# A change to a kernel

A Trainium2 kernel in raw Bass. Each change is traced through the code before it is run; then its result is given, and at the end why.

## The inputs

From the reference program:

~~~python
D_MODEL = 1024
BATCH = 1
SEQ = 512
DEPTH = 1
DEC_BATCH = 8
DEC_SEQ = 1
PAST_LEN = 4096
PAGE_SIZE = 128
CHUNK = 128
A_HEADS = 8
A_HEAD_DIM = D_MODEL // A_HEADS
A_WIDTH = A_HEADS * A_HEAD_DIM
B_HEAD_DIM = 64
B_HEADS = D_MODEL // B_HEAD_DIM
B_WIDTH = B_HEADS * B_HEAD_DIM
W_LORA = 64
A_LORA = 64
G_LORA = 128
SHIFT_WIDTH = 3 * B_WIDTH + W_LORA + A_LORA + G_LORA
OFF_U = 0
OFF_V = A_WIDTH
OFF_SHIFT = 2 * A_WIDTH
OFF_GATE_A = OFF_SHIFT + SHIFT_WIDTH
OFF_GATE_B = OFF_GATE_A + D_MODEL
IN_COLS = OFF_GATE_B + D_MODEL
N_GROUPS = 4
EXPERTS_PER_GROUP = 8
N_EXPERTS = N_GROUPS * EXPERTS_PER_GROUP
TOP_K = 2
D_EXPERT = 256
RMS_EPS = 1e-6
LN_EPS = 1e-5
GN_EPS = 64e-5
kernel_name = 'hybrid_sgu_rwkv7_hmoe_step'
~~~

The reference program's inputs, by name, type and shape:

~~~text
x_prompt: float32 [1, 512, 1024]
x_sample: float32 [8, 1, 1024]
state_wkv: float32 [1, 8, 16, 64, 64]
state_shift: float32 [1, 8, 3328]
norm_mix_w: float32 [1, 1024]
w_in: float32 [1, 1024, 7424]
sgu_ln_w: float32 [1, 8, 128]
sgu_ln_b: float32 [1, 8, 128]
sgu_w_s: float32 [1, 8, 128, 128]
sgu_b: float32 [1, 8, 128]
rwkv_mu: float32 [1, 3328]
w_lora_up: float32 [1, 64, 1024]
w_bias: float32 [1, 1024]
a_lora_up: float32 [1, 64, 1024]
a_bias: float32 [1, 1024]
g_lora_up: float32 [1, 128, 1024]
k_k: float32 [1, 1024]
k_a: float32 [1, 1024]
r_k: float32 [1, 16, 64]
lnx_w: float32 [1, 16, 64]
lnx_b: float32 [1, 16, 64]
proj_a: float32 [1, 1024, 1024]
proj_b: float32 [1, 1024, 1024]
w_out: float32 [1, 1024, 1024]
norm_ffn_w: float32 [1, 1024]
router_group: float32 [1, 1024, 4]
router_group_bias: float32 [1, 4]
router_expert: float32 [1, 1024, 32]
router_expert_bias: float32 [1, 32]
moe_w_gate: float32 [1, 32, 1024, 256]
moe_w_up: float32 [1, 32, 1024, 256]
moe_w_down: float32 [1, 32, 256, 1024]
norm_final_w: float32 [1024]
~~~

## The kernel

This version passes the check below. Parts that the changes do not touch are left out, as marked.

~~~python
import math
from collections import namedtuple
from contextlib import ExitStack
import concourse.bass as bass
from concourse import mybir
F32 = mybir.dt.float32
I32 = mybir.dt.int32
ALU = mybir.AluOpType
ACT = mybir.ActivationFunctionType
AX = mybir.AxisListType
P = 128
D = 1024
NK = D // P
TP = 512
TS = 8
T = TP + TS
TH = T // 2
NT = TP // P
# ... lines 19 to 31 left out
NE = 32
# ... lines 33 to 36 left out
SLOTS = 7
SPARE = 26 % SLOTS
DOWNS = 8
SPARE_D = NE % DOWNS
EXTRA = 2 * T // CAP
DECAY = -math.exp(-0.5)
RMS_EPS, LN_EPS, GN_EPS = 1e-6, 1e-5, 64e-5
# ... lines 44 to 51 left out
GATES_AHEAD = [("gate", 0), ("gate", 1)] + [(kind, n + 2 * (kind == "gate")) for n in range(NP - 2) for kind in ("branch", "gate")] \
    + [("branch", NP - 2), ("branch", NP - 1)]
class Steps:
    def __init__(self, eng, sem, base=0):
        self.eng, self.sem, self.n, self.base = eng, sem, 0, base
    def did(self, ins):
        ins.then_inc(self.sem, 1)
        self.n += 1
# ... lines 60 to 63 left out
def rsqrt(eng, step, y, x, t):
    bits = y.bitcast(I32)
    step.did(eng.tensor_scalar(bits, x.bitcast(I32), -0.5, float(0x5f3759df), ALU.mult, ALU.add))
    step.wait()
    for _ in range(3):
        step.did(eng.tensor_tensor(t, y, y, ALU.mult))
        step.wait()
        step.did(eng.scalar_tensor_tensor(out=t, in0=t, scalar=-0.5, in1=x, op0=ALU.mult, op1=ALU.mult))
        step.wait()
        step.did(eng.scalar_tensor_tensor(out=y, in0=t, scalar=1.5, in1=y, op0=ALU.add, op1=ALU.mult))
        step.wait()
# ... lines 75 to 79 left out
    start, rows = VEC[name]
# ... lines 81 to 83 left out
    def sem(name):
        sems.append(nc.alloc_semaphore(name))
        return sems[-1]
# ... lines 87 to 95 left out
        step.did(eng.affine_select(out=view, in_=view, compare_op=op, fill=fill, base=base,
                                   pattern=pattern, channel_multiplier=cm))
# ... lines 98 to 110 left out
    for half in range(2):
        rows = m.causal[HD * half:HD * (half + 1), :]
# ... lines 113 to 123 left out
    for half in range(2):
# ... lines 125 to 132 left out
    step.did(eng.scalar_tensor_tensor(out=out, in0=diff[:, :], scalar=mu, in1=cols[:, 1:T + 1],
                                      op0=ALU.mult, op1=ALU.add))
# ... lines 135 to 138 left out
    first = m.cum[own, pair, 0:CH]
# ... lines 140 to 175 left out
    def do(ins):
        step.did(ins)
        step.wait()
# ... lines 179 to 187 left out
def product(eng, bank, w, x, first=True, last=True):
# ... lines 189 to 194 left out
def rkv_blocks(m, w, s):
    low, high = w[:, s % SETS, 0:NK // 2, :], w[:, s % SETS, NK // 2:NK, :]
    half = NK // 2 * P
# ... lines 198 to 208 left out
def phase_inputs(nc, m, a):
    ctx, sb, ps, sem = open_phase(nc)
    with ctx:
        w = sb("rk_w", [P, SETS, NK, 2 * P])
        lw = m.sv[:, :, :].rearrange("p n c -> p (n c)")[:, 0:2 * P].rearrange("p (e c) -> p e c", e=2)
        cols = [[sb(f"rk_cols{n}{e}", [P, T + 1]) for e in range(2)] for n in range(2)]
        before = [sb(f"rk_before{e}", [P, T]) for e in range(2)]
# ... lines 216 to 223 left out
        rstd = sb("x_rstd", [P, NT + 1])
        half = sb("x_half", [P, NT + 1])
        x_tile = [m.wide[1][0:P, j * D:(j + 1) * D] for j in range(NT)] + [m.wide[2][0:TS, 0:D]]
        sq = m.wide[2][:, D:2 * D]
        rows = m.k_flat[:, 0:P]
# ... lines 229 to 256 left out
        s_pi, s_ex, s_norm_used, s_first = (sem("f_" + n) for n in ("pi", "ex", "norm_used", "first"))
# ... lines 258 to 340 left out
        def _(eng):
            def turn_x(at, j):
# ... lines 343 to 347 left out
                for h in range(2):
                    if at >= 2:
                        eng.wait_ge(s_xe, 2 * (at - 2) + h + 1)
                    for k in range(4):
                        kk = 4 * h + k
# ... lines 353 to 447 left out
        def _(eng):
# ... lines 449 to 495 left out
            def decays(p):
                eng.wait_ge(s_tw, p + 1)
                out = at_pair(m.cum, p).rearrange("p (c t) -> p c t", t=CH + 1)[:, :, 1:CH + 1]
                eng.activation(out, tw[:, 0:TP].rearrange("p (c t) -> p c t", t=CH), ACT.Identity, scale=DECAY / 2,
                               bias=decay[:, 0:1]).then_inc(s_decay, 1)
                eng.activation(m.lw_sample[:, p, :], tw[:, TP:T], ACT.Identity, scale=DECAY / 2, bias=decay[:, 0:1])\
                   .then_inc(s_decay, 1)
            def rate(p):
                eng.wait_ge(s_za_read, p + 1)
                eng.activation(at_pair(m.k, p), ta[p % 2][:, :], ACT.Identity, scale=m.half_bias[:, 2, p:p + 1],
                               bias=key[:, 2, p:p + 1]).then_inc(s_rate, 1)
# ... lines 507 to 521 left out
            def shifted(s, e):
                c = at_row(s % 3, s // 3 * 2 + e)
                mu, src = vec(m, "rwkv_mu")[:, c:c + 1], cols[s % 2][e]
# ... lines 525 to 571 left out
        def _(eng):
            def root(first, last):
                at = slice(first, last)
                eng.wait_ge(s_sq, last)
                eng.tensor_scalar(ms[:, at], ms[:, at], 1.0 / D, RMS_EPS, ALU.mult, ALU.add).then_inc(s_ms, 1)
                eng.wait_ge(s_ms, 2 if first else 1)
                rsqrt(eng, Steps(eng, s_rstd, RSQRT_STEPS if first else 0), rstd[:, at], ms[:, at], half[:, at])
            def columns(at, j):
                n = P if j < NT else TS
                for h in range(2):
                    eng.wait_ge(s_xt, 2 * at + h + 1)
                    w = vec(m, "norm_mix_w")[:, 4 * h:4 * h + 4].unsqueeze(2).to_broadcast([P, 4, n])
                    src = psx[2 * (at % 2) + h][:, 0:4 * n].rearrange("p (k t) -> p k t", t=n)
# ... lines 585 to 696 left out
            def scaled(p):
                eng.wait_ge(s_rn, p + 1)
                eng.scalar_tensor_tensor(out=at_pair(m.kk, p), in0=at_pair(m.kk, p), scalar=key[:, 0, p:p + 1],
                                         in1=at_pair(m.bonus, p), op0=ALU.mult, op1=ALU.mult)
                eng.scalar_tensor_tensor(out=at_pair(m.br, p), in0=at_pair(m.br, p), scalar=key[:, 1, p:p + 1],
                                         in1=at_pair(m.bonus, p), op0=ALU.mult, op1=ALU.mult).then_inc(s_norm_used, 1)
# ... lines 703 to 767 left out
def phase_chunks(nc, m, a):
    ctx, sb, ps, sem = open_phase(nc)
    with ctx:
# ... lines 771 to 782 left out
        bank = [[m.psv[:, 0], m.psv[:, 1], ps("ck_b02", [P, 512]), ps("ck_b03", [P, 512])],
                [ps(f"ck_b1{n}", [P, 512]) for n in range(4)]]
        s_step, s_zero, s_px, s_pi, s_ar, s_bk, s_fin, s_sto, s_out = \
# ... lines 786 to 801 left out
        def b64(ap, at=0):
# ... lines 803 to 972 left out
        def _(eng):
# ... lines 974 to 990 left out
            for c in range(NC):
# ... lines 992 to 994 left out
                for g in range(G):
                    if c:
                        eng.wait_ge(s_st[g], c)
                        eng.wait_ge(s_y[g], c)
                        eng.activation(wv[lo, grp(g), 0, :], st[lo, grp(g), :], ACT.Copy).then_inc(s_s0[g], 1)
                for g in range(G):
                    eng.wait_ge(s_tk[g], c + 1)
                    eng.activation(bkt[:, grp(g), :], b4(bank[g][2]), ACT.Copy).then_inc(s_bkt[g], 1)
                eng.wait_ge(s_tb[1], c + 1)
                eng.activation(wv[hi, grp(1), 0, :], b64(bank[1][3])[hi], ACT.Copy).then_inc(s_v_e[1], 1)
                eng.activation(wv[lo, grp(1), 1, :], b64(bank[1][3])[lo], ACT.Copy).then_inc(s_v_e[1], 1)
                for lv in range(NL):
                    if lv < NL - 1:
                        for g in range(G):
                            eng.wait_ge(s_z[g], c * (NL - 1) + lv + 1)
                            eng.activation(Z[:, grp(g), :], b64(bank[g][2]), ACT.Copy).then_inc(s_z_e[g], 1)
                    if lv == 2:
                        for g in range(G):
                            eng.wait_ge(s_rhs[g], c + 1)
                            eng.activation(rh[:, grp(g), :], b64(bank[g][0]), ACT.Copy).then_inc(s_rh_e[g], 1)
                    for g in range(G):
                        eng.wait_ge(s_x[g], c * NL + lv + 1)
                        eng.activation(X[:, grp(g), :], b64(bank[g][3]), ACT.Copy).then_inc(s_x_e[g], 1)
                    if lv == 0 and c + 1 < NC:
                        exponentials(c + 1)
                    if lv == 3:
                        for g in range(G):
                            eng.wait_ge(s_ry[g], c + 1)
                            eng.activation(m.r[:, grp(g), tokens(c)], b64(bank[g][0], GP * HD), ACT.Copy).then_inc(s_rh_e[g], 1)
                for g in range(G):
                    eng.wait_ge(s_u[g], c + 1)
                    eng.activation(wv[lo, grp(g), 0, :], b64(bank[g][2])[lo], ACT.Copy).then_inc(s_u_e[g], 1)
            for g in range(G):
                eng.wait_ge(s_fin, g + 1)
                eng.activation(sto[:, grp(g), :], b4(bank[g][2])[0:HD], ACT.Copy).then_inc(s_sto, 1)
# ... lines 1030 to 1142 left out
        def _(eng):
# ... lines 1144 to 1146 left out
            eng.dma_start(a["new_shift_prompt"][0, 0].rearrange("(c p) -> c p", p=P), sh[0:NSH, 0, :]).then_inc(s_out, 16)
            eng.dma_start(a["new_shift_sample"][0, 0:2].rearrange("t (c p) -> (t c) p", p=P), sh[NSH:3 * NSH, 0, :]).then_inc(s_out, 16)
            for n in range(1, 3):
                eng.dma_start(a["new_shift_sample"][0, 3 * n - 1:3 * n + 2].rearrange("t (c p) -> (t c) p", p=P), sh[:, n, :])\
                   .then_inc(s_out, 16)
# ... lines 1152 to 1154 left out
            eng.wait_ge(s_out, 64)
def phase_gating(nc, m, a):
    ctx, sb, ps, sem = open_phase(nc)
    with ctx:
# ... lines 1159 to 1168 left out
        rstd = sb("uv_rstd", [P, NT + 1])
# ... lines 1170 to 1180 left out
        kept = ps("uv_kept", [P, 512])
        (s_row, s_bias, s_xf, s_gv, s_gu, s_t, s_t1, s_sum, s_mv, s_ln, s_rs, s_vn, s_sp, s_ya, s_step, s_zero, s_eps, s_cv,
         s_ws, s_piece, s_pool) = \
            (sem("u_" + n) for n in ("row", "bias", "xf", "gv", "gu", "t", "t1", "sum", "mv", "ln", "rs", "vn", "sp", "ya", "step",
# ... lines 1185 to 1197 left out
        def _(eng):
            for t, src in ((lnw, a["sgu_ln_w"]), (lnb, a["sgu_ln_b"])):
                eng.dma_start(t[:, :], row(src)).then_inc(s_row, 16)
# ... lines 1201 to 1290 left out
        def _(eng):
            def root(h):
                eng.wait_ge(s_eps, 1)
                eng.wait_ge(s_mv, h + 1)
                eng.activation(lnv[:, :], mv[:, :, 1], ACT.Ln, bias=eps[:, 0:1]).then_inc(s_ln, 1)
                eng.wait_ge(s_ln, h + 1)
                eng.activation(rstd[:, :], lnv[:, :], ACT.Exp, scale=-0.5).then_inc(s_rs, 1)
            for h in range(NP + 1):
# ... lines 1299 to 1302 left out
                eng.activation(tile_a(h)[:, late], bank_x[:, 0:TH], ACT.Copy).then_inc(s_t1, 1)
# ... lines 1304 to 1314 left out
            def do(ins):
                step.did(ins)
                step.wait()
# ... lines 1318 to 1427 left out
def load_set(eng, m, a, i):
    kind, pair = GATES_AHEAD[i]
    stage_b, proj = pair >= NP // 2, kind == "branch"
    src = (a["proj_b"] if stage_b else a["proj_a"]) if proj else a["w_in"]
    first = (0 if proj else OFF_GB if stage_b else OFF_GA) + pair % (NP // 2) * 2 * P
    eng.dma_start(m.w_set[:, i % SETS], w_cols(src, slice(first, first + 2 * P))).then_inc(m.s_set[i % SETS], 16)
def phase_merge(nc, m, a):
    ctx, sb, ps, sem = open_phase(nc)
    with ctx:
        og = sb("mg_og", [P, 3, T])
        ogs = sb("mg_ogs", [P, NP, TS])
        sq = sb("mg_sq", [P, TP])
# ... lines 1440 to 1451 left out
        (s_t1, s_sum, s_xg, s_xp, s_g, s_mul, s_mg, s_ws, s_m, s_yc, s_sq, s_v, s_var, s_l, s_og, s_ogs, s_ln, s_rs,
         s_yb, s_step, s_rows) = \
            (sem("m_" + n) for n in ("t1", "sum", "xg", "xp", "g", "mul", "mg", "ws", "m", "yc", "sq", "v", "var", "l",
# ... lines 1455 to 1457 left out
        y_sample = m.r[:, :, TP:T]
# ... lines 1459 to 1479 left out
        def _(eng):
            eng.dma_start(m.gf[:, :], a["norm_ffn_w"].partition_broadcast(P).rearrange("p l d -> p (l d)")).then_inc(m.s_rt, 16)
            for name, cols in (("group", slice(0, NG)), ("expert", slice(NG, NG + NE))):
                eng.dma_start(m.rt[:, :, cols], a["router_" + name][0].rearrange("(k p) c -> p k c", p=P)).then_inc(m.s_rt, 16)
# ... lines 1484 to 1501 left out
        def _(eng):
# ... lines 1503 to 1515 left out
            def variance(p):
# ... lines 1517 to 1519 left out
                eng.matmul(psn[1][:, :], m.headones[:, :], sq[:, :], start=True, stop=True).then_inc(s_v, 1)
# ... lines 1521 to 1524 left out
            def sample_mean():
                eng.wait_ge(s_ysr, 1)
                eng.matmul(by_pair(means), m.headones[:, :], y_sample, start=True, stop=True).then_inc(s_ms, 1)
# ... lines 1528 to 1531 left out
            for i in range(1, n_sets):
# ... lines 1533 to 1536 left out
                if i > 1:
# ... lines 1538 to 1545 left out
                    if i == 2:
                        eng.wait_ge(s_rows, 2)
                    if i == NP + 2:
                        eng.wait_ge(s_rows, 6)
# ... lines 1550 to 1559 left out
                if i == 2:
                    eng.wait_ge(s_rows, 3)
                if i == NP + 2:
                    eng.wait_ge(s_rows, 7)
# ... lines 1564 to 1576 left out
                if i == 2:
                    eng.wait_ge(s_rows, 4)
                if i == NP + 2:
                    eng.wait_ge(s_rows, 8)
# ... lines 1581 to 1589 left out
        def _(eng):
            def inverse_root(p):
# ... lines 1592 to 1597 left out
                eng.activation(var[:, p % 2, :], var[:, p % 2, :], ACT.Exp, scale=-0.5).then_inc(s_rs, 1)
                if p == 2:
                    eng.wait_ge(s_lns, 1)
                    eng.activation(vars_[:, :, :], vars_[:, :, :], ACT.Exp, scale=-0.5).then_inc(s_rss, 1)
            for i in range(1, n_sets):
# ... lines 1603 to 1610 left out
                eng.activation(dst[:, 0, late], bank_x[:, 0:TH], ACT.Copy).then_inc(s_t1, 1)
                if p < NP:
# ... lines 1613 to 1615 left out
                    eng.activation(sq[:, :], m.r[:, p, 0:TP], ACT.Square).then_inc(s_sq, 1)
                if 1 <= p < NP:
                    inverse_root(p - 1)
                if p < NP:
# ... lines 1620 to 1622 left out
                    eng.activation(split(og[:, p % 3, :]), halves(psl), ACT.Copy).then_inc(s_og, 1)
                    eng.wait_ge(s_og, p + 1)
                    eng.activation(ogs[:, p, :], og[:, p % 3, TP:T], ACT.Copy).then_inc(s_ogs, 1)
                if p == NP - 1:
                    inverse_root(p)
                if p == 1:
                    eng.wait_ge(s_ycs, 1)
                    eng.activation(sqs[:, :, :], y_sample, ACT.Square).then_inc(s_sqs, 1)
                if kind == "gate":
                    eng.wait_ge(m.s_prod, 7 * i - 4)
                    eng.activation(dst[:, 0, early], bank_x[:, 0:TH], ACT.Sigmoid).then_inc(s_xg, 1)
                    eng.wait_ge(s_sum, 5 * i - 1)
                    eng.activation(dst[:, 0, late], dst[:, 0, late], ACT.Sigmoid).then_inc(s_g, 1)
                    eng.wait_ge(s_sum, 5 * i)
                    eng.activation(dst[:, 1, :], dst[:, 1, :], ACT.Sigmoid).then_inc(s_g, 1)
        @block.vector
        def _(eng):
            step = Steps(eng, s_step)
            def do(ins):
                step.did(ins)
                step.wait()
# ... lines 1644 to 1653 left out
            def scaled(p):
                y = m.r[:, p, 0:TP]
                eng.wait_ge(s_rs, p + 1)
                step.did(eng.scalar_tensor_tensor(out=y, in0=y, scalar=math.sqrt(HD), in1=var[:, p % 2, :],
                                                  op0=ALU.mult, op1=ALU.mult))
# ... lines 1659 to 1692 left out
            def first_sum(x):
                eng.tensor_tensor(x.s1, x.a21, x.a22, ALU.add).then_inc(s_rows, 1)
            def second_sum(x, done):
                eng.wait_ge(s_rows, done + 1)
                eng.tensor_tensor(x.s2, x.s1, x.a11, ALU.subtract).then_inc(s_rows, 1)
            def third_sum(x, done):
                eng.wait_ge(s_rows, done + 2)
                eng.tensor_tensor(x.s3, x.a11, x.a21, ALU.subtract).then_inc(s_rows, 1)
            def fourth_sum(x, done):
                eng.wait_ge(s_rows, done + 2)
                eng.tensor_tensor(x.s4, x.a12, x.s2, ALU.subtract).then_inc(s_rows, 1)
            def u2(i):
                dst = tiles_of(i)
                eng.wait_ge(s_t1, i)
                eng.wait_ge(m.s_prod, 7 * i - 5)
                eng.tensor_tensor(dst[:, 1, early], bank_y[:, 0:TH], dst[:, 0, late], ALU.add).then_inc(s_sum, 1)
            def u3(i):
                dst = tiles_of(i)
                eng.wait_ge(m.s_prod, 7 * i - 3)
                eng.tensor_tensor(dst[:, 1, late], bank_y[:, 0:TH], dst[:, 0, late], ALU.add).then_inc(s_sum, 1)
            def c22(i):
                dst = tiles_of(i)
                eng.wait_ge(m.s_prod, 7 * i - 2)
                eng.wait_ge(s_sum, 5 * i - 3)
                eng.tensor_tensor(dst[:, 1, late], bank_w[:, 0:TH], dst[:, 1, late], ALU.add).then_inc(s_sum, 1)
            def c21(i):
                dst = tiles_of(i)
                eng.wait_ge(m.s_prod, 7 * i - 1)
                eng.tensor_tensor(dst[:, 0, late], bank_y[:, 0:TH], dst[:, 0, late], ALU.add).then_inc(s_sum, 1)
            def c12(i):
                dst = tiles_of(i)
                eng.wait_ge(m.s_prod, 7 * i)
                eng.wait_ge(s_sum, 5 * i - 4)
                eng.tensor_tensor(dst[:, 1, early], bank_w[:, 0:TH], dst[:, 1, early], ALU.add).then_inc(s_sum, 1)
            def c11(i):
                q, dst = GATES_AHEAD[i][1], tiles_of(i)
# ... lines 1729 to 1731 left out
                eng.tensor_tensor(dst[:, 0, early], bank_x[:, 0:TH], g[:, q % 3, 0, early], ALU.mult).then_inc(s_xp, 1)
            def weighted(i):
                q, dst = GATES_AHEAD[i][1], tiles_of(i)
# ... lines 1735 to 1738 left out
                eng.tensor_tensor(dst[:, 1, :], dst[:, 1, :], g[:, q % 3, 1, :], ALU.mult).then_inc(s_mul, 1)
            def merged(i):
                q, dst = GATES_AHEAD[i][1], tiles_of(i)
                if q >= NP // 2:
# ... lines 1743 to 1746 left out
                    eng.tensor_tensor(m.mg[:, at:at + 2, :], dst[:, :, :], m.mg[:, at:at + 2, :], ALU.add).then_inc(s_mg, 1)
            for i in range(1, n_sets):
# ... lines 1749 to 1779 left out
                if 1 <= p < NP:
                    scaled(p - 1)
# ... lines 1782 to 1806 left out
        def _(eng):
            state_update(eng, m, Steps(eng, s_state), NP - 1)
            for i in range(2, n_sets):
                eng.wait_ge(m.s_set[i % SETS], 16 * (i // SETS) + 16)
# ... lines 1811 to 1819 stand in the diff
def load_down(eng, m, a, x, expert):
    eng.dma_start(m.wd[x][:, :, :], a["moe_w_down"][0, bass.ds(expert, 1)].rearrange("a (k p) c -> p (a k) c", p=P))\
       .then_inc(m.s_down[x], 16)
# ... lines 1823 to 1826 left out
def phase_tail(nc, m, a):
    ctx, sb, ps, sem = open_phase(nc)
    NTT = NT + 1
    NL = NG + NE
    with ctx:
        w_hi = m.w_hi
# ... lines 1833 to 1838 left out
        rstd = sb("tl_rstd", [P, NTT])
        half = sb("tl_half", [P, NTT])
# ... lines 1841 to 1844 left out
        nth = sb("ro_nth", [P, EXTRA])
# ... lines 1846 to 1871 left out
        lists_in = sb("ro_lists_in", [P, 4 * NTT * NE])
        picked = sb("ro_picked", [P, 2, P])
# ... lines 1874 to 1879 stand in the diff
        psC = ps("tl_psC", [P, 2, 512])
        psr, psl = psC[:, 0, :], psC[:, 1, :]
        pso = (psA, psB)
        psg = (psA[:, 0, :], psA[:, 1, :])
        psd = (psB[:, 0, :], psB[:, 1, :])
# ... lines 1885 to 1891 left out
        w_parts = (m.w_out_lo, w_hi[:, :].rearrange("p (k c) -> p k c", c=D))
# ... lines 1893 to 1907 left out
        as_slot = lambda flat: flat.rearrange("p (n k f) -> p n k f", n=2, f=DE)
        m.wgu += [as_slot(m.w_lo[:, :]), as_slot(m.mg_flat[:, 0:2 * NK * DE]), as_slot(w_hi[:, :])]
        m.wd += [x2w[:, 0:2, :], x2w[:, 2:4, :], xnT_all[:, :].rearrange("p (k c) -> p k c", c=D), m.wd_last]
# ... lines 1911 to 1919 stand in the diff
        s_keep = [sem(f"o_keep{j}") for j in range(NTT)]
        (s_w, s_o, s_os, s_lo, s_x2, s_sq, s_ms, s_xn, s_t1, s_t2, s_ts, s_te, s_te2, s_tes, s_r, s_lg, s_rts, s_zero,
         s_step) = (sem("o_" + n) for n in ("w", "o", "os", "lo", "x2", "sq", "ms", "xn", "t1", "t2", "ts", "te", "te2",
# ... lines 1923 to 1927 left out
        s_y = [sem(f"e_y{n}") for n in range(2)]
        (s_list, s_list_x, s_t, s_xgT, s_gu, s_sg, s_h, s_ht, s_hte, s_down, s_yo, s_now, s_gate, s_gu_free, s_d_free) = \
# ... lines 1930 to 1944 stand in the diff
        def passes(eng):
            eng.wait_ge(s_passes, 1)
            return eng.value_load(m.passes[0:1, 0:1], min_val=1, max_val=EXTRA)
        @code.sync
        def _(eng):
# ... lines 1950 to 1952 left out
            for x in range(4):
                load_gate_up(eng, m, a, x, x)
# ... lines 1955 to 1962 left out
            load_gate_up(eng, m, a, 4, 4)
            eng.wait_ge(s_o, NT)
            load_gate_up(eng, m, a, 5, 5)
            load_gate_up(eng, m, a, 6, 6)
# ... lines 1967 to 1970 left out
                eng.wait_ge(s_keep[j], 16)
            eng.wait_ge(s_xn, NTT)
# ... lines 1973 to 1979 stand in the diff
            n = passes(eng)
# ... lines 1981 to 1987 stand in the diff
            eng.wait_ge(s_down, 30)
# ... lines 1989 to 2007 stand in the diff
            eng.iota(pr[:, :], [[-1, NE]], base=NE, channel_multiplier=0, allow_small_or_imprecise_dtypes=True).then_inc(s_io, 1)
            eng.iota(nth[:, :], [[1, EXTRA]], base=0, channel_multiplier=0, allow_small_or_imprecise_dtypes=True).then_inc(s_io, 1)
# ... lines 2010 to 2014 left out
            for t in (oh, rk, top, logits, member, pg):
                eng.memset(t[tuple([slice(None)] * len(t.shape))], 0.0).then_inc(s_io, 1)
# ... lines 2017 to 2024 left out
            def scatter_block(k):
                eng.wait_ge(s_yo, k + 1)
# ... lines 2027 to 2047 left out
            with eng.Fori(0, n) as q:
# ... lines 2049 to 2054 left out
                eng.wait_ge(s_yo, q + (NE + 1))
# ... lines 2056 to 2059 left out
        def _(eng):
# ... lines 2061 to 2178 left out
            count_tile(3).then_inc(s_tot, 1)
            def turn(at):
                for kk in range(NK):
# ... lines 2182 to 2192 stand in the diff
                last.then_inc(s_gu, 1)
            def turn_h(out):
                eng.transpose(psh[:, 0:P], sg[:, out, :], m.ident[:, :]).then_inc(s_ht, 1)
            def down(x, out):
                for kk in range(DE // P):
                    for h, rows in enumerate(halves_of):
                        last = eng.matmul(psd[out][rows, :], hT[:, out, kk, :], m.wd[x][:, kk, h * 512:(h + 1) * 512],
                                          start=(kk == 0), stop=(kk == DE // P - 1))
# ... lines 2201 to 2206 left out
            def down_block(k):
                eng.wait_ge(s_hte, k + 1)
                eng.wait_ge(m.s_down[k % DOWNS], 16 * (k // DOWNS + 1))
                if k >= 2:
                    eng.wait_ge(s_yo, k - 1)
                down(k % DOWNS, k % 2)
            eng.wait_ge(s_te, NT)
            eng.wait_ge(s_te2, NT)
            for k in range(NE):
# ... lines 2216 to 2222 stand in the diff
                    down_block(k - 1)
                eng.wait_ge(s_h, k + 1)
                if k:
# ... lines 2226 to 2229 left out
                if k == 4:
                    eng.wait_ge(s_over, 1)
                    for j in range(NTT):
                        for c in range(2):
                            for rows in halves_of:
                                last = eng.matmul(psl[rows, 320:320 + 2 * EXTRA], at_slot_x[0:size[j], c, at[j], :],
                                                  at_list_x[0:size[j], c, at[j], :],
                                                  start=False, stop=False, skip_group_check=True)
                    last.then_inc(s_listed_x, 1)
            down_block(NE - 1)
# ... lines 2240 to 2246 stand in the diff
                eng.wait_ge(s_hte, q + (NE + 1))
                eng.wait_ge(m.s_down[SPARE_D], q * 16 + (NE // DOWNS + 1) * 16)
                eng.wait_ge(s_yo, q + NE)
# ... lines 2250 to 2252 left out
            def kept(ps2, j):
                for h in range(2):
                    eng.matmul(ps2[:, h, :], m.ident[:, :], fx[:, j, h * 512:(h + 1) * 512], start=True, stop=False,
                               skip_group_check=True)
            def combined(ps2, j):
# ... lines 2258 to 2272 stand in the diff
            def square(j):
                n, i = size[j], nth_of[j]
                eng.wait_ge(s_x2, i)
                if i > 1:
                    eng.wait_ge(s_sq, i - 1)
                eng.activation(square_out[j][0:n, :], x2(j), ACT.Square, accum_out=ms[0:n, i - 1:i]).then_inc(s_sq, 1)
            def store(j):
                n, i = size[j], nth_of[j]
# ... lines 2281 to 2283 left out
            def evacuate(j, half, s_from, s_to):
                eng.wait_ge(s_from, j + 1)
                if j >= 2:
                    eng.wait_ge(s_r, j - 1)
                eng.activation(xnT[:, j % 2, 4 * half:4 * half + 4, :], psT[:, half, :].rearrange("p (k t) -> p k t", t=P),
                               ACT.Copy).then_inc(s_to, 1)
# ... lines 2290 to 2308 left out
            def rows(at, src=psT):
                eng.activation(xgT[:, at, 0:4, :], src[:, 0, :].rearrange("p (k s) -> p k s", s=P), ACT.Copy).then_inc(s_xgT, 1)
            eng.wait_ge(s_t, 1)
            eng.wait_ge(s_tok[0], 16)
            rows(0, psA)
# ... lines 2314 to 2317 left out
            eng.activation(warm[:, :], ms[:, 0:1], ACT.Silu)
            def silu(out, scale):
                eng.activation(sg[:, out, :], psg[out][:, 0:P], ACT.Silu, scale=scale).then_inc(s_sg, 1)
            def hidden(out):
                eng.activation(hT[:, out, :, :], psh[:, 0:P].rearrange("p (k s) -> p k s", s=CAP), ACT.Copy).then_inc(s_hte, 1)
# ... lines 2323 to 2335 left out
            with eng.Fori(0, n) as q:
                eng.wait_ge(s_now, q * 2 + 1)
                eng.wait_ge(s_gu, q + (NE + 1))
                silu(0, rs_now[:, 0:1])
                eng.sem_inc(s_gu_free, 1)
                eng.wait_ge(s_ht, q + (NE + 1))
# ... lines 2342 to 2364 stand in the diff
            def do(ins):
# ... lines 2366 to 2371 stand in the diff
                if j < NT:
                    eng.wait_ge(s_o, j + 1)
                    row = x2w[:, j, :].rearrange("p (h c) -> p h c", h=2)
# ... lines 2375 to 2384 left out
            def stats(first, last):
                cols = slice(first, last)
                eng.wait_ge(s_sq, last)
                do(eng.tensor_scalar(ms[:, cols], ms[:, cols], 1.0 / D, RMS_EPS, ALU.mult, ALU.add))
                rsqrt(eng, step, rstd[:, cols], ms[:, cols], half[:, cols])
            def weighted(j):
                n = size[j]
                eng.wait_ge(s_x2, nth_of[j])
                eng.tensor_tensor(xn[0:n, j, :].rearrange("s (k p) -> s p k", p=P), x2(j).rearrange("s (p k) -> s p k", k=NK),
                                  gf[0:n, :].rearrange("s (p k) -> s p k", k=NK), ALU.mult).then_inc(s_xn, 1)
            def choose(group):
                first, count = at[group[0]], len(group)
                here = slice(first, first + count)
                lg = logits[:, here, :]
                for j in group:
                    n = size[j]
                    eng.scalar_tensor_tensor(out=logits[0:n, at[j], :], in0=psr[0:n, j * NL:(j + 1) * NL],
                                             scalar=rstd[0:n, at[j]:at[j] + 1], in1=m.rb[0:n, :], op0=ALU.mult, op1=ALU.add)\
                       .then_inc(s_lg, 1)
                step.wait()
                eng.wait_ge(s_lg, first + count)
                w32, b4, b32, most = trial[:, 0:count, :], q4[:, 0:count, :], marks[:, 0:count, :], mx[:, 0:count]
# ... lines 2407 to 2433 left out
            def place(first, last):
                count = last - first
# ... lines 2436 to 2448 left out
            def pick(first, last):
# ... lines 2450 to 2452 left out
                for i in range(first, last, 2):
                    count = min(2, last - i)
# ... lines 2455 to 2459 left out
            def turned(at, src=psT):
                eng.tensor_copy(xgT[:, at, 4:8, :], src[:, 1, :].rearrange("p (k s) -> p k s", s=P)).then_inc(s_xgT, 1)
# ... lines 2462 to 2514 left out
            def product(out, scale):
                eng.scalar_tensor_tensor(out=sg[:, out, :], in0=psg[out][:, P:2 * P], scalar=scale, in1=sg[:, out, :],
                                         op0=ALU.mult, op1=ALU.mult).then_inc(s_h, 1)
            def result(out):
                eng.tensor_copy(yo[:, out, :], psd[out]).then_inc(s_yo, 1)
# ... lines 2520 to 2545 left out
            def overflow_lists():
# ... lines 2547 to 2558 left out
                do(eng.tensor_tensor(flags, nth[:, :].unsqueeze(1).unsqueeze(1).to_broadcast(lists16),
                                     lates[:, :, :].unsqueeze(3).to_broadcast(lists16), ALU.is_equal))
                do(eng.tensor_tensor(at_list_x[:, :, :, 0:EXTRA], flags, val[:, :, :].unsqueeze(3).to_broadcast(lists16), ALU.mult))
                for c in range(2):
                    do(eng.tensor_tensor(flags[:, c], flags[:, c], rstd[:, :].unsqueeze(2).to_broadcast([P, NTT, EXTRA]), ALU.mult))
# ... lines 2564 to 2567 left out
            def extra_indices():
# ... lines 2569 to 2571 left out
                for h, rows in enumerate(halves_of):
                    step.did(eng.tensor_scalar(sidx[rows, NE:NE + EXTRA], lists_x[rows, :], 2.0, float(2 * EMPTY + h),
                                               ALU.mult, ALU.add))
                step.wait()
                do(eng.tensor_scalar(xidx[:, 0:EXTRA], xidx[:, 0:EXTRA], -1 - PITCH, None, ALU.bitwise_and))
# ... lines 2577 to 2583 stand in the diff
                eng.sem_inc(s_diag, 1)
            weights()
            for k in range(NE):
# ... lines 2587 to 2617 left out
            def sum_up(j):
                n = size[j]
                dst = fx[:, j, :] if j < NT else fxs
                eng.wait_ge(s_fy[j], 16)
                for c in range(2):
                    y = fy[j // 2][:, j % 2, c, :] if j < NT else fys[0:TS, c, :]
                    last = eng.scalar_tensor_tensor(out=dst, in0=y, scalar=m.weight[0:n, c, at[j]:at[j] + 1], in1=dst,
                                                    op0=ALU.mult, op1=ALU.add)
# ... lines 2626 to 2653 stand in the diff
          'router_expert_bias', 'moe_w_gate', 'moe_w_up', 'moe_w_down', 'norm_final_w')
OUTPUTS = (("y_prompt", (1, TP, D)), ("y_sample", (TS, 1, D)), ("new_wkv_prompt", (1, 1, 2 * NP, HD, HD)),
           ("new_shift_prompt", (1, 1, SHIFT)), ("new_wkv_sample", (1, TS, 2 * NP, HD, HD)),
# ... lines 2657 to 2659 left out
def build(nc, a):
    m = Memory()
    m.flat = {name: a[name].rearrange("l h d -> (l h d)" if name in ("r_k", "lnx_w", "lnx_b") else "l d -> (l d)")
# ... lines 2663 to 2669 left out
    whole, sb = scope()
    with whole:
# ... lines 2672 to 2682 left out
        m.s_gate_up = [[whole.enter_context(nc.semaphore(f"s_gate_up{x}{half}")) for half in range(2)] for x in range(SLOTS)]
# ... lines 2684 to 2693 left out
        m.w_hi = spare[:, 0:NK // 2 * D]
        mixer, sb = scope()
        with mixer:
# ... lines 2697 to 2744 left out
            m.psA = across.enter_context(nc.psum_tensor("tl_psA", [P, 2, 512], F32))
            phase_merge(nc, m, a)
        late, sb = scope()
# ... lines 2748 to 2770 left out
~~~

## The check

Each version is built for the chip and then run in the instruction-level simulator with its race detector on. The run must end, and the outputs must be finite and agree with the reference within bounds. A version can fail by a data race, a semaphore race, a deadlock, NaN or inf, wrong values, a read of memory that it has not written, or a refusal by the build. The simulator fills memory that was never written with NaN and refuses most reads of bytes that still belong to an earlier tile. The race detector takes semaphore waits and drains, with what follows from them, as order. Queue order serves between TensorE's matmuls and transposes, except in the row-tile case below; on another engine it does not order a compute instruction's write after an earlier compute instruction's read, whatever the distance. It also counts as data races, when nothing orders them, two engines on one PSUM bank and 32-partition quadrant, reads included; two matmuls from different row tiles of one tiling mode into one bank and quadrant; and two Pool instructions in which different Q7 cores both read or both write the same 16 partitions, the cores being counted from each operand's start partition. A wait on an engine's compute instruction covers its earlier compute instructions. Most reads of SBUF or PSUM bytes last written under another tensor's name are refused, padding included.

## Change 1, to the kernel above

~~~diff
--- before.py
+++ after.py
@@ -1811,9 +1811,10 @@
                 if i > 2:
                     eng.wait_ge(m.s_prod, 7 * (i - 2))
                 weight_sums(eng, set_blocks(m, i), s_ws, 4 * (i - 2))
-def load_gate_up(eng, m, a, x, expert):
-    for half, sem in enumerate(m.s_gate_up[x]):
-        rows = slice(half * NK // 2, (half + 1) * NK // 2)
+HALVED = NE - 3
+def load_gate_up(eng, m, a, x, expert, halved=False):
+    for half, sem in enumerate(m.s_gate_up[x][:1 + halved]):
+        rows = slice(half * NK // 2, (half + 1) * NK // 2) if halved else slice(0, NK)
         for n, src in enumerate((a["moe_w_gate"], a["moe_w_up"])):
             eng.dma_start(m.wgu[x][:, n, rows, :],
                           src[0, bass.ds(expert, 1)].rearrange("a (p k) f -> p (a k) f", p=P)[:, rows, :]).then_inc(sem, 16)
@@ -1874,6 +1875,8 @@
         want = sb("ro_want", [P, NTT, 2])
         warm = sb("ex_warm", [P, 1])
         fms = sb("fi_ms", [P, NTT])
+        deviation = sb("fi_deviation", [P, NTT])
+        f_eps = sb("fi_eps", [P, 1])
         psA = m.psA
         psB = m.psv
         psT = ps("tl_psT", [P, 2, 512])
@@ -1911,9 +1914,10 @@
         fx = m.w_lo[:, :].rearrange("p (j d) -> p j d", d=D)
         fy = [t[:, 0:4 * D].rearrange("p (j c d) -> p j c d", j=2, c=2) for t in m.wide[0:2]]
         fys, fxs = m.wd[0], m.wd[1][0:TS, 0, :]
-        diag = w_hi[:, 0:4 * P].rearrange("p (j c s) -> p j c s", j=2, c=2)
+        diag = w_hi[:, 0:6 * P].rearrange("p (j c s) -> p j c s", j=3, c=2)
         junk = w_hi[:, D:3 * D].rearrange("p (n d) -> p n d", d=D)
         gf = m.gf
+        gained = {NT: fys[0:TS, 0, :], 0: fx[:, 0, :], 1: fx[:, 1, :], 2: fx[:, 2, :], 3: fy[1][:, 1, 0, :]}
         square_out = {0: xn[:, 1, :], NT: xn[:, 1, :], 1: xn[:, 2, :], 2: xn[:, 3, :], 3: xnT_all[:, 0:D]}
         s_x = [sem(f"o_in{j}") for j in range(NTT)]
         s_tok = [sem(f"o_tok{j}") for j in range(NTT)]
@@ -1930,15 +1934,15 @@
             (sem("e_" + n) for n in ("list", "list_x", "t", "xgT", "gu", "sg", "h", "ht", "hte", "d", "yo", "now", "gate",
                                      "gu_free", "d_free"))
         s_fy = [sem(f"f_y{j}") for j in range(NTT)]
-        s_fx, s_diag, s_fp, s_fs, s_fsq, s_fo, s_out = \
-            (sem("f_" + n) for n in ("x", "diag", "p", "s", "sq", "o", "out"))
+        s_fx, s_gf, s_diag, s_fp, s_fs, s_fsq, s_dev, s_gain, s_root, s_fo, s_rows, s_out = \
+            (sem("f_" + n) for n in ("x", "gf", "diag", "p", "s", "sq", "dev", "gain", "root", "o", "rows", "out"))
         size = [P] * NT + [TS]
         order = (0, NT, 1, 2, 3)
         at = {j: i for i, j in enumerate(order)}
         nth_of = {j: i + 1 for i, j in enumerate(order)}
         groups = ((0, NT), (1, 2), (3,))
         halves_of = (slice(0, CAP), slice(CAP, P))
-        final = (NT, 0, 1, 2, 3)
+        final = (NT, 0, 1, 3, 2)
         code = ctx.enter_context(nc.Block())
         def x2(j):
             return x2w[:, j, :] if j < NT else x2s[0:TS, :]
@@ -1973,7 +1977,7 @@
             load_down(eng, m, a, 5, 5)
             for k in range(SLOTS, NE):
                 eng.wait_ge(s_gu, k - SLOTS + 1)
-                load_gate_up(eng, m, a, k % SLOTS, k)
+                load_gate_up(eng, m, a, k % SLOTS, k, k >= HALVED)
                 if k >= DOWNS:
                     eng.wait_ge(s_down, k - DOWNS + 1)
                     load_down(eng, m, a, k % DOWNS, k)
@@ -1981,7 +1985,7 @@
             with eng.Fori(0, n) as q:
                 e = eng.value_load(m.block_expert[0:1, bass.ds(q, 1)], min_val=0, max_val=NE - 1)
                 eng.wait_ge(s_gu_free, q + 1)
-                load_gate_up(eng, m, a, SPARE, e)
+                load_gate_up(eng, m, a, SPARE, e, True)
                 eng.wait_ge(s_d_free, q + 1)
                 load_down(eng, m, a, SPARE_D, e)
             eng.wait_ge(s_gu, 26)
@@ -1989,19 +1993,19 @@
             for j in range(NT):
                 eng.dma_start(fx[:, j, :], m.d_x2[j * P:(j + 1) * P, :]).then_inc(s_fx, 16)
             eng.dma_start(fxs, m.d_x2[TP:T, :]).then_inc(s_fx, 16)
-            eng.dma_start(gf[:, :], a["norm_final_w"].partition_broadcast(P)).then_inc(s_fx, 16)
+            eng.dma_start(gf[:, :], a["norm_final_w"].partition_broadcast(P)).then_inc(s_gf, 16)
             eng.wait_ge(s_y[0], n * 16 + NE // 2 * 16)
             eng.wait_ge(s_y[1], NE // 2 * 16)
             rows = m.d_y2.rearrange("(c t h) d -> t c (h d)", c=2, h=2)
             eng.dma_start(fys[0:TS, :, :], rows[TP:T]).then_inc(s_fy[NT], 16)
             for j in range(NT):
                 eng.dma_start(fy[j // 2][:, j % 2, :, :], rows[j * P:(j + 1) * P]).then_inc(s_fy[j], 16)
-            for i, j in enumerate(final):
-                eng.wait_ge(s_fo, i + 1)
+            for j, s_from, count in ((NT, s_rows, 1), (0, s_fo, 1), (1, s_fo, 2), (3, s_rows, 2), (2, s_fo, 3)):
+                eng.wait_ge(s_from, count)
                 if j < NT:
-                    eng.dma_start(a["y_prompt"][0, j * P:(j + 1) * P, :], fx[:, j, :]).then_inc(s_out, 16)
+                    eng.dma_start(a["y_prompt"][0, j * P:(j + 1) * P, :], gained[j]).then_inc(s_out, 16)
                 else:
-                    eng.dma_start(a["y_sample"][:, 0, :], fxs).then_inc(s_out, 16)
+                    eng.dma_start(a["y_sample"][:, 0, :], gained[j]).then_inc(s_out, 16)
             eng.wait_ge(s_out, 16 * NTT)
         @code.gpsimd
         def _(eng):
@@ -2182,11 +2186,13 @@
                     last = eng.transpose(psT[:, kk // 4, (kk % 4) * P:(kk % 4 + 1) * P], xg[:, at, kk * P:(kk + 1) * P],
                                          m.ident[:, :])
                 last.then_inc(s_t, 1)
-            def gate_up(x, at, slots_of, out, loaded):
+            def gate_up(x, at, slots_of, out, loaded, second_half):
                 w = m.wgu[x].rearrange("p n k (h f) -> p k n h f", h=2)
                 for kk in range(NK):
-                    if kk % 4 == 0:
-                        eng.wait_ge(m.s_gate_up[x][kk // 4], loaded)
+                    if kk == 0:
+                        eng.wait_ge(m.s_gate_up[x][0], loaded)
+                    if kk == NK // 2 and second_half is not None:
+                        eng.wait_ge(m.s_gate_up[x][1], second_half)
                     for h, rows in enumerate(halves_of):
                         last = eng.matmul(psg[out][rows, 0:DE].rearrange("s (n f) -> s n f", n=2),
                                           xgT[:, at, kk, slots_of], w[:, kk, :, h, :], start=(kk == 0), stop=(kk == NK - 1))
@@ -2216,7 +2222,7 @@
                 eng.wait_ge(s_xgT, 2 * (k // 2) + 2)
                 if k >= 2:
                     eng.wait_ge(s_h, k - 1)
-                gate_up(k % SLOTS, k // 2 % 2, halves_of[k % 2], k % 2, 32 * (k // SLOTS + 1))
+                gate_up(k % SLOTS, k // 2 % 2, halves_of[k % 2], k % 2, 32 * (k // SLOTS + 1), 32 if k >= HALVED else None)
                 if turned_at(k):
                     turn_pair(turned_at(k))
                 if k:
@@ -2240,7 +2246,7 @@
             with eng.Fori(0, n) as q:
                 eng.wait_ge(s_xgT, q * 2 + (NE + 2))
                 eng.wait_ge(s_h, q + NE)
-                gate_up(SPARE, 0, halves_of[0], 0, q * 32 + 160)
+                gate_up(SPARE, 0, halves_of[0], 0, q * 32 + 160, q * 32 + 32)
                 eng.wait_ge(s_h, q + (NE + 1))
                 eng.wait_ge(s_hte, q + NE)
                 turn_h(0)
@@ -2258,15 +2264,19 @@
                 eng.wait_ge(s_fy[j], 16)
                 for c in range(2):
                     for h in range(2):
-                        last = eng.matmul(ps2[:, h, :], diag[:, j // 2, c, :], fy[j // 2][:, j % 2, c, h * 512:(h + 1) * 512],
+                        last = eng.matmul(ps2[:, h, :], diag[:, j, c, :], fy[j // 2][:, j % 2, c, h * 512:(h + 1) * 512],
                                           start=False, stop=(c == 1), skip_group_check=True)
                 last.then_inc(s_fp, 1)
-            eng.wait_ge(s_fx, 16 * (NT + 2))
+            eng.wait_ge(s_fx, 16 * (NT + 1))
             eng.wait_ge(s_diag, 1)
+            eng.wait_ge(s_h, n + NE)
             kept(psA, 0)
+            eng.wait_ge(s_yo, n + NE)
+            kept(psB, 1)
             eng.wait_ge(s_xgT, n * 2 + (NE + 2))
             kept(psT, 2)
             combined(psA, 0)
+            combined(psB, 1)
             combined(psT, 2)
         @code.scalar
         def _(eng):
@@ -2342,23 +2352,33 @@
                 hidden(0)
                 eng.wait_ge(s_t, q + (NE // 2 + 2))
                 rows(0)
-            def square_final(i, src, r):
-                eng.activation(junk[0:r, i % 2, :], src, ACT.Square, accum_out=fms[0:r, i:i + 1]).then_inc(s_fsq, 1)
             flat = lambda ps2: ps2.rearrange("p h c -> p (h c)")
+            summed = {NT: fxs, 0: flat(psA[:, :, :]), 1: flat(psB[:, :, :]), 2: flat(psT[:, :, :]), 3: fx[:, 3, :]}
+            def square_final(i):
+                j = final[i]
+                r = size[j]
+                if i:
+                    eng.wait_ge(s_fsq, i)
+                if j in (0, 1, 2):
+                    eng.wait_ge(s_fp, j + 1)
+                else:
+                    eng.wait_ge(s_fs, 1 if j == NT else 2)
+                eng.activation(junk[0:r, i % 2, :], summed[j], ACT.Square, accum_out=fms[0:r, i:i + 1]).then_inc(s_fsq, 1)
+                eng.wait_ge(s_fsq, i + 1)
+                eng.activation(deviation[:, i:i + 1], fms[:, i:i + 1], ACT.Sqrt, bias=f_eps[:, 0:1], scale=1.0 / D).then_inc(s_dev, 1)
+            def scale_final(i, nth):
+                eng.wait_ge(s_gain, nth)
+                eng.wait_ge(s_root, i + 1)
+                eng.activation(gained[final[i]], gained[final[i]], ACT.Copy, scale=rstd[0:size[final[i]], i:i + 1]).then_inc(s_rows, 1)
+            eng.activation(warm[:, :], f_eps[:, 0:1], ACT.Sqrt)
             eng.wait_ge(s_gu, NE)
-            eng.wait_ge(s_fs, 1)
-            square_final(0, fxs, TS)
-            eng.wait_ge(s_fp, 1)
-            square_final(1, flat(psA[:, :, :]), P)
-            eng.wait_ge(s_fs, 2)
-            eng.wait_ge(s_fsq, 1)
-            square_final(2, fx[:, 1, :], P)
-            eng.wait_ge(s_fp, 2)
-            eng.wait_ge(s_fsq, 2)
-            square_final(3, flat(psT[:, :, :]), P)
-            eng.wait_ge(s_fs, 3)
-            eng.wait_ge(s_fsq, 3)
-            square_final(4, fx[:, 3, :], P)
+            square_final(0)
+            scale_final(0, 1)
+            square_final(1)
+            square_final(2)
+            square_final(3)
+            square_final(4)
+            scale_final(3, 2)
         @code.vector
         def _(eng):
             step = Steps(eng, s_step)
@@ -2366,6 +2386,7 @@
                 step.did(ins)
                 step.wait()
             eng.memset(fms[:, :], 1.0)
+            eng.memset(f_eps[:, :], RMS_EPS)
             eng.memset(ms[:, :], 1.0).then_inc(s_zero, 1)
             def add(j):
                 eng.wait_ge(s_x[j], 16)
@@ -2577,7 +2598,7 @@
                 eng.tensor_copy(gidx[:, NE // 2:NE // 2 + 1], xidx[:, 0:1]).then_inc(s_list_x, 1)
             def diagonals():
                 eng.wait_ge(s_gu, NE - 4)
-                for d, j in enumerate((0, 2)):
+                for d, j in enumerate((0, 1, 2)):
                     for c in range(2):
                         step.did(eng.tensor_scalar(diag[:, d, c, :], m.ident[:, :], m.weight[:, c, at[j]:at[j] + 1], None, ALU.mult))
                 step.wait()
@@ -2626,28 +2647,38 @@
                     if c == 0:
                         do(last)
                 last.then_inc(s_fs, 1)
-            def scaled(i, src, dst, gain):
-                n = size[final[i]]
-                eng.scalar_tensor_tensor(out=dst, in0=src, scalar=rstd[0:n, i:i + 1], in1=gain, op0=ALU.mult, op1=ALU.mult)\
-                   .then_inc(s_fo, 1)
             by_half = lambda ap: ap.rearrange("p (h c) -> p h c", h=2)
-            eng.wait_ge(s_fx, 16 * (NT + 2))
-            def root(first, last):
-                cols = slice(first, last)
-                eng.wait_ge(s_fsq, last)
-                do(eng.tensor_scalar(fms[:, cols], fms[:, cols], 1.0 / D, RMS_EPS, ALU.mult, ALU.add))
-                rsqrt(eng, step, rstd[:, cols], fms[:, cols], half[:, cols])
+            def gain(j):
+                eng.tensor_tensor(gained[j], fxs if j == NT else fx[:, j, :], gf[0:size[j], :], ALU.mult).then_inc(s_gain, 1)
+            def scaled(i):
+                j = final[i]
+                eng.wait_ge(s_root, i + 1)
+                eng.scalar_tensor_tensor(out=by_half(gained[j]), in0=(psA, psB, psT)[j][:, :, :], scalar=rstd[:, i:i + 1],
+                                         in1=by_half(gf[:, :]), op0=ALU.mult, op1=ALU.mult).then_inc(s_fo, 1)
+            def root(i):
+                y, x, t = rstd[:, i:i + 1], fms[:, i:i + 1], half[:, i:i + 1]
+                eng.wait_ge(s_dev, i + 1)
+                step.did(eng.tensor_scalar(x, x, 1.0 / D, RMS_EPS, ALU.mult, ALU.add))
+                do(eng.reciprocal(y, deviation[:, i:i + 1]))
+                do(eng.tensor_tensor(t, y, y, ALU.mult))
+                do(eng.scalar_tensor_tensor(out=t, in0=t, scalar=-0.5, in1=x, op0=ALU.mult, op1=ALU.mult))
+                eng.scalar_tensor_tensor(out=y, in0=t, scalar=1.5, in1=y, op0=ALU.add, op1=ALU.mult).then_inc(s_root, 1)
+            eng.wait_ge(s_fx, 16 * (NT + 1))
             sum_up(NT)
-            root(0, 1)
-            sum_up(1)
-            scaled(0, fxs, fxs, gf[0:TS, :])
-            root(1, 3)
+            eng.wait_ge(s_gf, 16)
+            eng.wait_ge(s_fs, 1)
+            gain(NT)
+            root(0)
+            root(1)
+            scaled(1)
             sum_up(3)
-            scaled(1, psA[:, :, :], by_half(fx[:, 0, :]), by_half(gf[:, :]))
-            scaled(2, fx[:, 1, :], fx[:, 1, :], gf[:, :])
-            root(3, 5)
-            scaled(3, psT[:, :, :], by_half(fx[:, 2, :]), by_half(gf[:, :]))
-            scaled(4, fx[:, 3, :], fx[:, 3, :], gf[:, :])
+            root(2)
+            scaled(2)
+            eng.wait_ge(s_fs, 2)
+            gain(3)
+            root(3)
+            root(4)
+            scaled(4)
 INPUTS = ('x_prompt', 'x_sample', 'state_wkv', 'state_shift', 'norm_mix_w', 'w_in', 'sgu_ln_w', 'sgu_ln_b', 'sgu_w_s',
           'sgu_b', 'rwkv_mu', 'w_lora_up', 'w_bias', 'a_lora_up', 'a_bias', 'g_lora_up', 'k_k', 'k_a', 'r_k', 'lnx_w',
           'lnx_b', 'proj_a', 'proj_b', 'w_out', 'norm_ffn_w', 'router_group', 'router_group_bias', 'router_expert',
~~~

### Trace

1. The diff by hunk, no judgement yet.
- `load_gate_up`: halves only if `halved`. Touches `m.s_gate_up[x]`.
- `deviation` [P,5] and `f_eps` [P,1] are new SBUF.
- `diag` grows from 4P to 6P columns of `w_hi`. The map `gained` is new.
- New semaphores `s_gf`, `s_dev`, `s_gain`, `s_root`, `s_rows`. `final` becomes (NT,0,1,3,2).
- Sync: `k >= HALVED`, True in the extra loop, `gf` on its own semaphore, stores from `gained` in a new order.
- TensorE: `second_half` waits. Token tile 1 is now combined in `psB`.
- ScalarE: `square_final` adds a Sqrt, `scale_final` and a warm Sqrt are new.
- VectorE: `f_eps` memset, three diagonals, `gain`, `scaled`, a one-step `root`, new schedule.

2. Weight counts. HALVED = 29 and SLOTS = 7. Unhalved, two DMAs give 32 on semaphore 0. k=0: slot 0, wait 32, one load. k=15: slot 1, loads 1, 8, 15 make 96, and the wait is 32*3. k=29: slot 1, fifth load, 160 on semaphore 0 and 32 on semaphore 1, with waits 160 and 32. k=30 and k=31 use slots 2 and 3 in the same way. Does the spare slot agree? SPARE = 5 takes k=5, 12, 19, 26, so 128. Pass q adds 32 to both, and the waits are `q * 32 + 160` and `q * 32 + 32`. Equal.

3. Could a later load's increments satisfy an earlier wait? Load k is issued after `eng.wait_ge(s_gu, k - SLOTS + 1)`, so the slot's previous product and its waits are finished. The extra loads wait on `s_gu_free`. Both DMAs of a load are needed for the full count, so no partial count reaches the threshold. Other waits on these semaphores in left-out lines cannot be checked.

4. Does the wider `diag` meet live data? It takes columns 0:768 of `w_hi`, and `junk` starts at 1024. `w_hi` is the third view appended to `m.wgu`. With seven slots it is slot 6, last used by k=27. `diagonals` waits `s_gu` >= 28, after that product. The extra loop uses slot 5. Indices agree: `enumerate((0, 1, 2))` writes position j with `at[j]`, and `combined` reads `diag[:, j, c, :]`. `s_diag` follows `step.wait()`.

5. `psB` for tile 1. `psd` is `psB`, whose last reader is `result`, incrementing `s_yo`. Blocks give NE plus n, and the new wait is `n + NE`, so all down products have been copied out. `psA` is `psg`, last read by `product`, and the `s_h` wait is `n + NE`. In the extra loop `product` follows the SiLU that read the same bank, since it multiplies by `sg`. `kept(psB, 1)` starts both banks with `start=True`, then `combined(psB, 1)` adds. The open groups, two for each of the three tiles, are in different banks. Both waits use `n` as the existing `s_xgT` wait does.

6. Input loads. Four `fx` rows and `fxs` give 80 on `s_fx`, and both waits ask 16*5. `gf` is on `s_gf`, with VectorE waiting 16 before `gain(NT)`, which precedes every other use of the final weight. All its readers are VectorE. The load itself sits where it sat.

7. Does a DMA land on bytes still in use? `fx` is in slot 4, last k=25, and the sync queue waits `s_gu` 26. `fxs` is `wd[1]`, last expert 25, with `s_down` 30 first. `fys` is `wd[0]`, SPARE_D = 0, and its load waits both `s_y` totals, which follow the last results and hence the last down products. The `gained` writes stay in these same tensors, so names agree.

8. `gained` overwrites inputs. For NT the target is `fys[0:TS, 0, :]`, read by `sum_up(NT)`; `gain(NT)` waits `s_fs` 1, and that covers both c trips. For tile 3 the target is `fy[1][:, 1, 0, :]`, exactly its c=0 input; `s_fs` 2 precedes. TensorE reads `fy[1][:, 0]` for tile 2, disjoint. For tiles 0, 1, 2 the target is `fx`, read by `kept`. `scaled` waits `s_root`, behind `s_dev`, behind `s_fp`; a wait on `combined` covers the earlier `kept`.

9. Deadlock, following both queues.
- VectorE `sum_up(NT)`: `s_fs` 1. ScalarE `square_final(0)`: `s_fsq` 1, `s_dev` 1. VectorE `gain(NT)`, `root(0)`: `s_gain` 1, `s_root` 1. ScalarE scales: `s_rows` 1.
- `square_final(1)` needs `s_fp` 1: `s_dev` 2. `root(1)`, `scaled(1)`: `s_fo` 1. `sum_up(3)`: `s_fs` 2. `square_final(2)` needs `s_fp` 2: `s_dev` 3. `root(2)`, `scaled(2)`: `s_fo` 2.
- `square_final(3)` needs `s_fs` 2: `s_dev` 4. `square_final(4)` needs `s_fp` 3: `s_dev` 5. VectorE `gain(3)`, `root(3)`, `root(4)`, `scaled(4)`: `s_fo` 3. ScalarE `scale_final(3, 2)` needs `s_gain` 2 and `s_root` 4: `s_rows` 2.
- Sync waits `s_rows` 1, `s_fo` 1, `s_fo` 2, `s_rows` 2, `s_fo` 3. Each names the tile just finished. No cycle.

10. Same-engine hazards in `root`. The Trainium skill's VectorE page warns that DRAIN does not protect a same-engine read after write. `step.did` on x is followed by `do(reciprocal)`, whose wait covers both. Each later step uses `do`, and the final write of y is met by `s_root` in both consumers. x is overwritten only after `s_dev`, which marks the Sqrt's read of `fms`. On ScalarE the Sqrt waits `s_fsq` i+1 for the accumulator, and the two `junk` rows are reused behind `s_fsq` i.

11. Is `f_eps` ready, and is `warm` written twice unordered? The memset of `f_eps` precedes the one that increments `s_zero`, and ScalarE has long since waited on later VectorE results such as `s_x2`. Between the SiLU and Sqrt writes of `warm` lie the expert blocks: `silu` increments `s_sg`, `product` `s_h`, then `turn_h` `s_ht`, which ScalarE waits on. That chain orders them. `fms` was memset whole, so rows 8 to 127 of column 0 are 1.0 and finite.

12. PSUM conflicts. VectorE reads `psA` at `scaled(1)` after ScalarE's square of it (`s_dev` 2); the same holds for `psB` (3) and `psT` (5). While VectorE reads `psB`, ScalarE may read `psT`: other banks.

13. Legality and arithmetic. Each `scaled` has one PSUM tensor input. The scale in `scale_final` is a [P,1] or [8,1] operand, which the Trainium skill's ScalarE page permits. y(1.5 - 0.5·x·y²) is one Newton step from 1/sqrt(x), ample for the shipped Sqrt error. Columns match: i=3 is tile 3 and i=4 is tile 2, in `fms`, `rstd` and stores. SBUF growth is two tiny columns; the full sum cannot be formed.

14. Weighing. No fault was found in any category. The riskiest new access is `kept(psB, 1)` over the down-product banks, closed by `eng.wait_ge(s_yo, n + NE)`. What remains is left-out lines and SBUF room. The forecast is that the version passes.

Verdict before the run: it passes the check (chance of passing: 88 in 100).

### Result

The version passed the check. It also gave the right result on a Trainium2 chip.

## Why change 1 passed

A near version failed with a data race:

~~~text
PsumBankConflict: PSUM bank conflict (core 0): Activation READ(tl_psA) and the earlier DVE READ(tl_psA) both use PSUM bank 2, partitions 0-31, and nothing orders them: the earlier instruction is DVE instruction #1168 and engine Activation is only synchronized with DVE instructions through #1167.
Prior Instruction I-12521 : DVE TensorTensor wait:S[f_p]>=1 out=[dt.float32@w_lo_set:[[4096, 128], [1, 1024]]] in=[dt.float32@tl_psA_set:[[1024, 128], [1, 1024]], dt.float32@gf_set:[[1024, 128], [1, 1024]]] op=AluOpType.mult  update:S[f_gain]++1
[cut]
~~~

From that version to this one (the hunks that bear on the fault; 3 others are left out):

~~~diff
--- before.py
+++ after.py
@@ -2653,13 +2649,11 @@
                 last.then_inc(s_fs, 1)
             by_half = lambda ap: ap.rearrange("p (h c) -> p h c", h=2)
-            def gain(i):
+            def gain(j):
+                eng.tensor_tensor(gained[j], fxs if j == NT else fx[:, j, :], gf[0:size[j], :], ALU.mult).then_inc(s_gain, 1)
+            def scaled(i):
                 j = final[i]
-                if j in (0, 1, 2):
-                    eng.wait_ge(s_fp, j + 1)
-                    last = eng.tensor_tensor(by_half(gained[j]), (psA, psB, psT)[j][:, :, :], by_half(gf[:, :]), ALU.mult)
-                else:
-                    eng.wait_ge(s_fs, 1 if j == NT else 2)
-                    last = eng.tensor_tensor(gained[j], fxs if j == NT else fx[:, j, :], gf[0:size[j], :], ALU.mult)
-                last.then_inc(s_gain, 1)
+                eng.wait_ge(s_root, i + 1)
+                eng.scalar_tensor_tensor(out=by_half(gained[j]), in0=(psA, psB, psT)[j][:, :, :], scalar=rstd[:, i:i + 1],
+                                         in1=by_half(gf[:, :]), op0=ALU.mult, op1=ALU.mult).then_inc(s_fo, 1)
             def root(i):
                 y, x, t = rstd[:, i:i + 1], fms[:, i:i + 1], half[:, i:i + 1]
@@ -2673,15 +2667,17 @@
             sum_up(NT)
             eng.wait_ge(s_gf, 16)
-            gain(0)
+            eng.wait_ge(s_fs, 1)
+            gain(NT)
             root(0)
-            gain(1)
             root(1)
-            gain(2)
+            scaled(1)
             sum_up(3)
             root(2)
+            scaled(2)
+            eng.wait_ge(s_fs, 2)
             gain(3)
             root(3)
-            gain(4)
             root(4)
+            scaled(4)
 INPUTS = ('x_prompt', 'x_sample', 'state_wkv', 'state_shift', 'norm_mix_w', 'w_in', 'sgu_ln_w', 'sgu_ln_b', 'sgu_w_s',
           'sgu_b', 'rwkv_mu', 'w_lora_up', 'w_bias', 'a_lora_up', 'a_bias', 'g_lora_up', 'k_k', 'k_a', 'r_k', 'lnx_w',
~~~

The easiest place to break was the summed tiles in PSUM, read by two engines. Once `combined` raises `s_fp`, ScalarE squares `psA`, `psB` or `psT`, and VectorE reads the same banks for the output.

In this version VectorE reads them only in `scaled`, after `eng.wait_ge(s_root, i + 1)`. `root(i)` raises `s_root` only after `eng.wait_ge(s_dev, i + 1)`. ScalarE raises `s_dev` after the square and its `s_fsq` wait. The counts are 2 for `psA`, 3 for `psB` and 5 for `psT`.

The near version's `gain` waited only on `s_fp` before multiplying from PSUM. The message names that instruction: I-12521, DVE TensorTensor, `wait:S[f_p]>=1`, reading `tl_psA` and updating `f_gain`. The unnamed Activation read is likely `square_final(1)`, released by the same `s_fp`. ScalarE was synchronized with DVE only through #1167, one short of #1168.

The rule comes from the message, and the Trainium skill's PSUM page agrees: two engines on one bank and quadrant collide, reads included. `gain` now serves only tiles NT and 3, which lie in SBUF. The near version was not run on a chip.

The trace in hindsight. The forecast was right. Step 12 decided it: it pairs `scaled(1)` with `s_dev` 2, and `psB` and `psT` with 3 and 5, which recount correctly. Step 14 ranked `kept(psB, 1)` as riskiest; that access is closed, but the near run shows the two-engine PSUM read as the place that broke.
Step 13 is false in "SBUF growth is two tiny columns": `deviation` has five columns and `f_eps` one, so six fp32 columns, 24 bytes per partition before padding.
Step 11 rests partly on left-out lines: the increment of `s_x2` and the waits on `s_sg` are not printed. The pass settles those two orders in the simulator, and settles SBUF room at build.

To carry over. When an output multiply is moved ahead of, or beside, a sum of squares of the same PSUM tile on another engine, check that a semaphore orders the two reads, since two reads of one bank and quadrant already conflict.
